# A change to a kernel

A Trainium2 kernel in raw Bass. Each change is traced through the code before it is run; then its result is given, and at the end why.

## The inputs

From the reference program:

~~~python
D_MODEL = 1024
BATCH = 1
SEQ = 1024
DEPTH = 1
CHUNK = 64
PLE_DIM = 256
D_CONV = D_MODEL
CONV_WIDTH = 31
D_POOL = D_MODEL
N_POOL_GROUPS = 4
POOL_GROUP = D_POOL // N_POOL_GROUPS
POOL_WINDOWS = (2, 4, 8, 16)
N_BRANCHES = 2
D_IN = 2 * D_CONV + D_POOL + N_BRANCHES * D_MODEL
N_EXPERTS = 64
TOP_K = 8
N_GROUPS = 8
TOPK_GROUPS = 4
D_EXPERT = 256
D_SHARED = 256
ROUTED_SCALE = 2.5
MOE_BLOCK = 128
NORM_EPS = 1e-6
kernel_name = 'hybrid_conv_pool_moe_block'
_drawn_inputs = setup_inputs
def setup_inputs(seed: int = 0) -> dict:
    key = jax.random.key(seed)
    ks = iter(jax.random.split(key, 40))
    L, D = DEPTH, D_MODEL
    def nrm(shape, scale):
        return jax.random.normal(next(ks), shape, jnp.float32) * scale
    def gain(shape):
        return 1.0 + nrm(shape, 0.05)
    return {
        'x': nrm((BATCH, SEQ, D), 1.0),
        'p': nrm((DEPTH, BATCH, SEQ, PLE_DIM), 1.0),
        'g_mix': gain((L, D)),
        'w_in': nrm((L, D, D_IN), D ** -0.5),
        'b_in': nrm((L, D_IN), 0.02),
        'w_dw': nrm((L, CONV_WIDTH, D_CONV), CONV_WIDTH ** -0.5),
        'b_dw': nrm((L, D_CONV), 0.02),
        'g_cln': gain((L, D_CONV)),
        'b_cln': nrm((L, D_CONV), 0.02),
        'w_conv_out': nrm((L, D_CONV, D), D_CONV ** -0.5),
        'b_conv_out': nrm((L, D), 0.02),
        'w_pool': nrm((L, N_POOL_GROUPS, POOL_GROUP, POOL_GROUP), POOL_GROUP ** -0.5),
        's_pool': 1.0 + nrm((L, D_POOL), 0.1),
        'w_out': nrm((L, D, D), D ** -0.5),
        'g_ffn': gain((L, D)),
        'w_router': nrm((L, D, N_EXPERTS), D ** -0.5),
        'b_router': nrm((L, N_EXPERTS), 0.01),
        'w_e_gate': nrm((L, N_EXPERTS, D, D_EXPERT), D ** -0.5),
        'w_e_up': nrm((L, N_EXPERTS, D, D_EXPERT), D ** -0.5),
        'w_e_down': nrm((L, N_EXPERTS, D_EXPERT, D), D_EXPERT ** -0.5),
        'w_s_gate': nrm((L, D, D_SHARED), D ** -0.5),
        'w_s_up': nrm((L, D, D_SHARED), D ** -0.5),
        'w_s_down': nrm((L, D_SHARED, D), D_SHARED ** -0.5),
        'g_ple': gain((L, D)),
        'w_ple_gate': nrm((L, D, D), D ** -0.5),
        'w_ple': nrm((L, PLE_DIM, D), PLE_DIM ** -0.5),
        'g_final': gain((D,)),
    }
def setup_inputs(seed=0):
    import zlib
    import numpy as np
    out = dict(_drawn_inputs(seed))
    spreads = {}
    factors = {'g_ple': 8.0}
    for name, (base, spread) in spreads.items():
        noise = np.random.default_rng([zlib.crc32(name.encode()), seed]).standard_normal(out[name].shape)
        drawn = base * np.exp(spread * noise) if base else spread * noise
        out[name] = __import__('jax').numpy.asarray(drawn.astype(out[name].dtype))
    for name, factor in factors.items():
        out[name] = (out[name] * factor).astype(out[name].dtype)
    return out
~~~

## The kernel

This version passes the check below. Parts that the changes do not touch are left out, as marked.

~~~python
import concourse.bass as bass
from concourse import mybir
from contextlib import ExitStack
import math
F32 = mybir.dt.float32
F32R = mybir.dt.float32r
I32 = mybir.dt.int32
U32 = mybir.dt.uint32
ALU = mybir.AluOpType
ACT = mybir.ActivationFunctionType
AX = mybir.AxisListType
P = 128
D = 1024
S = 1024
KC = D // P
HALF = 512
NH = S // HALF
# ... lines 18 to 20 left out
WINDOWS = (2, 4, 8, 16)
# ... lines 22 to 29 left out
E, GROUPS, TOP_GROUPS, TOP_K, FF = 64, 8, 4, 8, 256
# ... lines 31 to 33 left out
EX = E + 3
NT = S // P
TE, TK = NT * E, NT * TOP_K
LESS = 64
# ... lines 38 to 42 left out
def wait_at(eng, sem, value, gate):
    eng.wait_ge(sem, value)
    eng.sem_inc(gate, 1)
# ... lines 46 to 50 left out
    def at(self, name, offset, shape, dtype):
        size = 4 * math.prod(shape[1:])
        assert offset % 32 == 0 and offset + size <= self.top, (name, offset + size, self.top)
        t = self.nc.alloc_sbuf_tensor_at(name, shape, dtype, offset=self.base + offset)
        return t.ap() if hasattr(t, "ap") and callable(t.ap) else t[:]
KB = 1024
CONST = 0
RUN = 3840
# ... lines 59 to 73 left out
def dense_chunk(nc, ks, wh, wl, x_hi, x_lo, out, before=None):
    for i, k in enumerate(ks):
        if before:
            before(i)
        cols = slice(i * P, (i + 1) * P)
        for h in range(NH):
            t = slice(h * HALF, (h + 1) * HALF)
# ... lines 81 to 85 left out
def build(nc, i, out):
# ... lines 87 to 89 left out
    off = [CONST]
# ... lines 91 to 101 left out
    wcount = const("wcount", len(WINDOWS) * UPAD).rearrange("p (g t) -> p g t", g=len(WINDOWS))
    upper = const("upper", P)
# ... lines 104 to 110 stand in the diff
    w_hi = m.at("w_hi", W_HI, [P, 2, D], F32R)
    w_lo = m.at("w_lo", W_LO, [P, 2, D], F32R)
    gates = [ctx.enter_context(nc.semaphore(f"past_wait_{n}")) for n in ("sp", "pe", "pool", "act", "dve")]
    banks = [ctx.enter_context(nc.psum_tensor(f"bank{b}", [P, 2, HALF], F32)) for b in range(4)]
# ... lines 115 to 125 left out
    def split_weights(pool, n):
# ... lines 127 to 132 left out
        nc.gpsimd.tensor_tensor(w_lo[:, s], raw[:, s], w_hi[:, s], ALU.subtract).then_inc(w_split, 1)
# ... lines 134 to 141 left out
    with ExitStack() as c:
        sem = lambda n: first_sems.new(f"first_{n}")
# ... lines 144 to 159 left out
        def _(sp):
# ... lines 161 to 173 left out
        def _(pool):
# ... lines 175 to 189 left out
        def _(act):
# ... lines 191 to 204 left out
            for k in range(KC):
                act.wait_ge(scaled, k + 1)
                nc.scalar.copy(x_hi[:, k, :], ht[:, k % 2]).then_inc(rounded, 1)
# ... lines 208 to 212 left out
        def _(pe):
# ... lines 214 to 229 left out
            for n in range(1, FIRST):
                pe.wait_ge(w_split, n + 1)
                if n == 3:
                    pe.wait_ge(rooted, NH)
                dense_chunk(nc, range(KC), w_hi[:, n % 2], w_lo[:, n % 2], xu_hi, xu_lo, slots[n]).then_inc(done, 1)
        @block.vector
        def _(dve):
            dve.wait_ge(gains, 16 * len(early_small))
            for k in range(KC):
                dve.wait_ge(raw_rounded, k + 1)
                nc.vector.scalar_tensor_tensor(out=xu_lo[:, k, :], in0=res[:, k, :], scalar=g_mix[:, k:k + 1], in1=xu_hi[:, k, :],
                                               op0=ALU.mult, op1=ALU.subtract).then_inc(raw_low, 1)
# ... lines 242 to 248 left out
            dve.wait_ge(inverse, NH)
# ... lines 250 to 257 left out
            def split(k):
                dve.wait_ge(rounded, k + 1)
                nc.vector.tensor_tensor(x_lo[:, k, :], ht[:, k % 2], x_hi[:, k, :], ALU.subtract).then_inc(low, 1)
# ... lines 261 to 289 left out
    wp_raw = m.at("wp_raw", CONST + 4 * KB, [P, 4 * P], F32)
    wp_hi, wp_lo = m.at("wp_hi", CONST + 6 * KB, [P, 4 * P], F32R), m.at("wp_lo", CONST + 8 * KB, [P, 4 * P], F32R)
# ... lines 292 to 297 left out
    run_sq = m.at("run_sq", CONST + RUN, [P, S], F32)
    wr = m.at("wr", CONST + RUN + 4 * KB, [P, KC, E + 1], F32)
# ... lines 300 to 302 left out
    spare_d = [nc.dram_tensor(f"spare_rows{q}", (S + P, 8), I32).ap() for q in range(3)]
# ... lines 304 to 306 left out
    lane_at, block_at = [CONST + 6 * KB, FREE + 12 * KB, FREE + 92 * KB], [FREE + q * KB for q in (16, 22, 84)]
# ... lines 308 to 311 left out
    beyond_i = m.at("beyond_i", FREE + 22 * KB, [P, TE], I32)
# ... lines 313 to 325 left out
    table = m.at("table", CONST + 5376, [P, COLS], I32)
    score, sel, masked = (m.at(n, CONST + (4 + 2 * j) * KB, [P, TE], F32) for j, n in enumerate(("score", "sel", "masked")))
# ... lines 328 to 332 left out
    before, m1 = small("before", GROUPS * GROUPS), small("m1", E)
    ramp, own = small("ramp", LISTS + 1), small("own", 1)
    m2, dup, g_score, g_keep, g_pen = (small(n, E) for n in ("m2", "dup", "gsc", "keep", "pen"))
    top8, place_i, block_of, lane_of = small("top8", TK), small("place_i", TK, I32), small("block_of", TK), small("lane_of", TK)
    den, token, vacant = small("den", NT), small("token", NT), m.at("vacant", CONST + 6 * KB, [P, LISTS], F32)
    rt8, inv8 = small("rt8", NT), m.at("inv8", FREE + 31 * KB, [P, NT], F32)
    count, blocks_f, cum, slot_f = (small(n, EX) for n in ("count", "blocks", "cum", "slotf"))
    count_i = small("counti", EX, I32)
# ... lines 341 to 344 left out
    UP = 2 * FF * KC
    DOWN = FF // P * D
# ... lines 347 to 349 left out
    XK, FK = X_HI // KB, FREE // KB
# ... lines 351 to 354 left out
    dh = [spot("dn_hi0", XK + 56, DOWN, F32R), spot("dn_hi1", FK + 8, DOWN, F32R)]
    dl = [spot("dn_lo0", XK + 80, DOWN, F32R), spot("dn_lo1", FK + 16, DOWN, F32R)]
# ... lines 357 to 359 left out
    low_sum, g_sum = spot("low_sum", FK + 84, 2 * FF), spot("g_sum", FK + 86, 2 * FF)
    hid, sgm = spot("hid", FK + 72, FF), spot("sgm", FK + 73, FF)
    hth, htl = spot("hth", FK + 74, FF, F32R), spot("htl", FK + 75, FF, F32R)
    y = [spot("y0", FK + 76, D), spot("y1", FK + 88, D), spot("y2", FK + 92, D)]
    o8 = [FREE + 96 * KB]
    def room(name, n, dtype=F32):
# ... lines 366 to 371 stand in the diff
    assert o8[0] <= XG0
# ... lines 373 to 378 stand in the diff
    wg_lo = [spot(f"wg_lo{k}", w_rooms[k], D, F32R) for k in range(KC)]
# ... lines 380 to 391 left out
    g_row = m.at("g_row", CONST + 6 * KB, [P, D], F32)
    sum1, root1, inv1, sum2, root2, inv4 = (m.at(n, CONST + 5184 + 32 * q, [P, NT], F32)
                                            for q, n in enumerate(("sum1", "root1", "inv1", "sum2", "root2", "inv4")))
    G = len(WINDOWS)
    CO, OUT, END, ALL = IN_CHUNKS, IN_CHUNKS + KC, IN_CHUNKS + 2 * KC, IN_CHUNKS + 2 * KC + 4
    at = {kind_ch: n for n, kind_ch in enumerate(IN_ORDER)}
# ... lines 398 to 402 left out
    with ExitStack() as c:
        sem = mix_sem
        normed_last = sem("normed_last")
        read, glu, tap, padded, window = sem("read"), sem("glu"), sem("tap"), sem("padded"), sem("window")
# ... lines 407 to 411 left out
        wp_in, wp_rounded, wp_split = sem("wp_in"), sem("wp_rounded"), sem("wp_split")
# ... lines 413 to 419 left out
        sem = lambda n: sems.new(f"route_{n}")
# ... lines 421 to 433 left out
        sem = lambda n: sems.new(f"expert_{n}")
        gate_kept = sem("gate_kept")
        gu_in = [[sem(f"gu_in{s}_{p}") for p in range(PIECES)] for s in range(2)]
        dn_in = [sem("dn_in0"), sem("dn_in1")]
        gu_rounded, gu_split = sem("gu_rounded"), sem("gu_split")
        dn_rounded, dn_split = sem("dn_rounded"), sem("dn_split")
# ... lines 440 to 443 left out
        h_flipped, h_rounded, h_split, downed, y_read = (
# ... lines 445 to 451 stand in the diff
        acc1_in, acc0_in = [sem("acc1_in0"), sem("acc1_in1")], [sem("acc0_in0"), sem("acc0_in1")]
# ... lines 453 to 458 left out
        halves = [slice(h * HALF, (h + 1) * HALF) for h in range(NH)]
# ... lines 460 to 462 left out
        stored = lambda k: 32 * ROOM[:k].count(ROOM[k])
        lg3 = slots[3].rearrange("p (t e) -> p t e", t=NT)
        def plan_of(eng, e):
            _, values = nc.values_load_multi_w_load_instructions(
                plan[0:1, bass.ds(e, 1), :].rearrange("p a x -> p (a x)"), engines=[eng.engine], min_val=0, max_val=COLS - 2)
            return values
        def further(b, j):
            return nc.s_assert_within(b + j, 0, COLS - 2, skip_runtime_bounds_check_because=(
                "the experts' blocks are at most E + (S * TOP_K - 9 * (LESS + 1)) / LESS together"))
        @block.sync
        def _(sp):
            def load_group(g):
                if g:
                    sp.wait_ge(wp_split, g)
                sp.dma_start(wp_raw[:], i["w_pool"][:, g * 4 * P:(g + 1) * 4 * P]).then_inc(wp_in, 16)
# ... lines 478 to 499 left out
            for n in range(FIRST + 2, ALL):
                load_chunk(sp, n)
                if n == OUT:
                    sp.wait_ge(grouped, KC)
                    sp.dma_start(wr[:, :, 0:E], i["w_router"]).then_inc(wp_in, 16)
# ... lines 505 to 519 left out
            sp.dma_start(sdn_raw.rearrange("p (f n) -> p f n", n=D), i["w_s_down"].rearrange("f p n -> p f n")
                         ).then_inc(wp_in, 16)
# ... lines 522 to 524 left out
            pieces = [slice(p * PIECE, (p + 1) * PIECE) for p in range(PIECES)]
            sp.wait_ge(done, ALL)
            for e in range(2):
                for p, w in enumerate(pieces):
                    sp.dma_start(rg[e][:, w], i["w_gu"][e][:, w]).then_inc(gu_in[e][p], 16)
# ... lines 530 to 536 stand in the diff
            with sp.Fori(1, E // 2) as r:
                for s in range(2):
# ... lines 539 to 542 left out
                    wait_at(sp, dn_split, r * 4 + (2 * s - 2), g)
                    sp.dma_start(rd[1 - s][:], flat_row(i["w_dn"], r * 2 + (s - 1))).then_inc(dn_in[1 - s], 16)
            sp.wait_ge(dn_split, 2 * (E - 1))
# ... lines 546 to 562 left out
                sp.dma_start(out[n * P:(n + 1) * P, cols], out_t[n % 2][:, cols]).then_inc(out_stored[n % 2], 16)
            sp.wait_ge(wg_rounded, 1)
# ... lines 565 to 570 stand in the diff
                if n >= 3:
                    sp.wait_ge(out_made, n - 2)
                    store(n - 3, slice(0, D))
            for n in range(NT - 3, NT - 1):
                sp.wait_ge(out_made, n + 1)
                store(n, slice(0, D))
# ... lines 577 to 585 left out
        def _(pool):
# ... lines 587 to 603 left out
            def average(ch):
# ... lines 605 to 608 left out
                window_step(nc.gpsimd.tensor_tensor(mixed[:, ch], last[:, UPAD:], ub[:, UPAD:], ALU.subtract))
# ... lines 610 to 614 left out
            def split_group(g):
# ... lines 616 to 618 left out
                nc.gpsimd.tensor_tensor(wp_lo[:], wp_raw[:], wp_hi[:], ALU.subtract).then_inc(wp_split, 1)
                for k in range(2):
                    ch = 2 * g + k
                    pool.wait_ge(q_rounded, ch + 1)
                    nc.gpsimd.tensor_tensor(q_lo[:, k], mixed[:, ch], q_hi[:, k], ALU.subtract).then_inc(q_split, 1)
# ... lines 624 to 632 left out
            for n in range(FIRST + 1, END + 2):
# ... lines 634 to 652 left out
                if n == OUT + 1:
                    pool.wait_ge(grouped, KC)
                    nc.gpsimd.memset(wr[:, :, E:E + 1], 0.0)
                    pool.wait_ge(wp_in, 16 * (G + 1))
# ... lines 657 to 681 left out
            nc.gpsimd.memset(xg[0][:], 0.0).then_inc(emptied, 1)
            pool.wait_ge(gs_made, 2)
            pool.wait_ge(chosen, 1)
            nc.gpsimd.memset(xg[1][:], 0.0).then_inc(emptied, 1)
            pool.wait_ge(plan_made, 1)
            second = plan_of(pool, 1)[0]
            g = gates[2]
            def gather(q, b, count_sem, count, rows_read=None):
# ... lines 690 to 693 left out
                wait_at(pool, count_sem, count, g)
                nc.gpsimd.indirect_dma_start(xg[q][:], None, h2_d, bass.IndirectOffsetOnAxis(ap=cur[q][:], axis=0),
                                             bounds_check=S - 1, oob_is_err=False).then_inc(gathered[q], 16)
            def scatter(a, q, b):
                nc.gpsimd.tensor_copy(cur[3 + q][:], table[:, bass.ds(b, 1)]).then_inc(picked_y, 1)
                wait_at(pool, picked_y, b + 1, g)
                wait_at(pool, y_read, b + 2, g)
                nc.gpsimd.indirect_dma_start(acc_d[a], bass.IndirectOffsetOnAxis(ap=cur[3 + q][:], axis=0), y[q][:], None,
                                             bounds_check=S - 1, oob_is_err=False, compute_op=ALU.add).then_inc(scattered[q], 16)
            for q in range(3):
                pool.wait_ge(rows_out[q], 32 * ROOM.count(q))
            pool.wait_ge(gates_out, 16)
            pool.wait_ge(table_made, 1)
            pool.wait_ge(emptied, 2)
            gather(0, 0, picked, 1)
            gather(1, second, picked, 2)
            nc.gpsimd.memset(dh[1][:].bitcast(F32), 0.0).then_inc(emptied, 1)
            nc.gpsimd.memset(dl[1][:].bitcast(F32), 0.0).then_inc(emptied, 1)
            nc.gpsimd.memset(xg[2][:], 0.0).then_inc(emptied, 1)
            pool.wait_ge(emptied, 5)
            with pool.If(plan_of(pool, 0)[1] > 1):
# ... lines 715 to 717 left out
                                             ).then_inc(scattered[q], 16)
            pool.wait_ge(res_out[0], 16)
# ... lines 720 to 732 stand in the diff
                    with pool.If(more <= 1):
                        with pool.If(next_more > 1):
                            gather(2, further(b, 2), picked_x, behind + 1)
                    wait_at(pool, scattered[s], r * 16 + 16, g)
                    wait_at(pool, scattered[2], behind * 16 + 16, g)
                    scatter(s, s, b)
                    with pool.If(more > 1):
                        with pool.Fori(1, more) as j:
                            bj = further(b, j)
                            with pool.If(j < more - 1):
                                wait_at(pool, gathered[2], (behind + j) * 16, g)
                                gather(2, further(bj, 1), picked_x, behind + j + 1, bj + 2)
                            with pool.If(j >= more - 1):
                                with pool.If(next_more > 1):
                                    wait_at(pool, gathered[2], (behind + j) * 16, g)
                                    gather(2, further(bj, 2), picked_x, behind + j + 1, bj + 2)
# ... lines 749 to 755 stand in the diff
            pool.sem_inc(acc_ready, 1)
            scatter(0, 0, b)
# ... lines 758 to 760 left out
            pool.sem_inc(acc_ready, 1)
        @block.tensor
        def _(pe):
# ... lines 764 to 781 left out
            def total_of(src, slot, signal):
                for h in range(NH):
                    t = slice(h * HALF, (h + 1) * HALF)
                    last = nc.tensor.matmul(slots[slot][:, t], ones[:], src[:, t], start=True, stop=True)
                last.then_inc(signal, 1)
            def group(g):
# ... lines 788 to 792 left out
                for oc in range(2):
# ... lines 794 to 796 left out
                    for k in range(2):
                        cols = slice(k * 256 + oc * P, k * 256 + oc * P + P)
                        for h in range(NH):
                            t = slice(h * HALF, (h + 1) * HALF)
# ... lines 801 to 824 left out
            def logits(k):
# ... lines 826 to 828 left out
                for h in range(NH):
                    t = slice(h * HALF, (h + 1) * HALF)
                    nc.tensor.matmul(slots[2][0:E + 1, t], wr[:, k, :], res1[:, k, t], start=(k == 0), stop=False)
            def sum_of_squares(src, last):
                for h in range(NH):
                    t = slice(h * HALF, (h + 1) * HALF)
                    mm = nc.tensor.matmul(slots[2][0:E + 1, t], pick[:], src[:, t], start=False, stop=last)
# ... lines 836 to 943 left out
            def flip_less():
                for k in range(KC):
                    last = nc.tensor.transpose(X_L[:, k], xg[2][0:LESS, k * P:(k + 1) * P], ident[0:LESS, 0:LESS])
                last.then_inc(flipped, 1)
            def up_less(s):
                for k in range(KC):
                    x, w = slice(k * P, (k + 1) * P), slice(k * 2 * FF, (k + 1) * 2 * FF)
# ... lines 951 to 953 left out
            def flip_hidden(b):
                wait_at(pe, hidden, b + 1, g)
                for f in range(FF // P):
                    last = nc.tensor.transpose(H_T[:, f * P:(f + 1) * P], hid[:, f * P:(f + 1) * P], ident[:])
                last.then_inc(h_flipped, 1)
            def up_high(q, s, k):
                x, w = slice(k * P, (k + 1) * P), slice(k * 2 * FF, (k + 1) * 2 * FF)
                nc.tensor.matmul(G_P[q], xh[q][:, x], gh[s][:, w], start=(k == 0), stop=False)
                return nc.tensor.matmul(G_P[q], xh[q][:, x], gl[s][:, w], start=False, stop=(k == KC - 1))
            def up_low(q, s, k):
                x, w = slice(k * P, (k + 1) * P), slice(k * 2 * FF, (k + 1) * 2 * FF)
                nc.tensor.matmul(G_P[q], xl[q][:, x], gh[s][:, w], start=False, stop=False)
            def up(q, s, ks):
                for k in ks:
# ... lines 968 to 970 left out
                    if not k:
# ... lines 972 to 992 stand in the diff
            pe.wait_ge(gathered[0], 16)
            flip_rows(0)
            pe.wait_ge(sd_read, KC - 1)
            pe.wait_ge(emptied, 4)
# ... lines 997 to 1003 stand in the diff
                    wait_at(pe, gu_split, r * 8 + (4 * s + 2), g)
# ... lines 1005 to 1008 left out
                    with pe.If(more > 1):
# ... lines 1010 to 1017 stand in the diff
                            flip_hidden(bj)
                            wait_at(pe, x_split, bj + 2, g)
                            up_less(s)
# ... lines 1021 to 1028 stand in the diff
                for k in range(PLE // P):
                    x = slice(k * S + n * P, k * S + (n + 1) * P)
                    for h in range(NH):
                        w = slice(2 * S + k * D + h * HALF, 2 * S + k * D + (h + 1) * HALF)
# ... lines 1033 to 1044 left out
            def gate_product(n):
# ... lines 1046 to 1050 left out
                for h in range(NH):
                    o, t = slots[n % 2][:, halves[h]], halves[h]
                    for k in range(KC):
# ... lines 1054 to 1057 left out
                        x = slice(k * P, (k + 1) * P)
                        nc.tensor.matmul(o, xt_hi[n % 2][:, x], wg_hi[k][:, t], start=(k == 0), stop=False)
# ... lines 1060 to 1072 stand in the diff
            embed(7)
            for n in range(NT):
                gate_product(n)
        @block.scalar
        def _(act):
# ... lines 1078 to 1099 left out
            def round_group(g):
                act.wait_ge(wp_in, 16 * (g + 1))
# ... lines 1102 to 1105 left out
                nc.scalar.copy(wp_hi[:], wp_raw[:]).then_inc(wp_rounded, 1)
                for k in range(2):
                    ch = 2 * g + k
                    act.wait_ge(window, pool_steps[ch + 1])
                    nc.scalar.copy(q_hi[:, k], mixed[:, ch]).then_inc(q_rounded, 1)
# ... lines 1111 to 1121 left out
            act.sem_inc(read, FIRST)
# ... lines 1123 to 1155 left out
            for k in range(KC):
                act.wait_ge(swished, k + 1)
                nc.scalar.copy(x_hi[:, k, :], conv[:, k]).then_inc(a_rounded, 1)
            take(6)
            take(7)
            for ch in range(KC):
                act.wait_ge(merged, ch + 1)
                nc.scalar.copy(y_hi[:, ch, :], mixed[:, ch]).then_inc(y_rounded, 1)
            for s in range(2):
                act.wait_ge(staged[s], 16 * KC)
            def keep_rows(k):
# ... lines 1167 to 1169 left out
                nc.scalar.copy(x1_cols[k][:], row_slot(k)).then_inc(rows_kept, 1)
# ... lines 1171 to 1177 left out
            for k in range(KC):
# ... lines 1179 to 1182 left out
                if k >= 6:
                    act.wait_ge(rows_out[k - 6], 32 * ROOM.count(k - 6))
# ... lines 1185 to 1190 left out
            nc.scalar.copy(lg[0:E + 1, :], slots[2][0:E + 1, :]).then_inc(lg_out, 1)
# ... lines 1192 to 1196 left out
            def take_up(c):
                act.wait_ge(done, END + c + 1)
                nc.scalar.copy((gs[0][:], us[:, 0], gs[1][:], us[:, 1])[c], slots[c % 2]).then_inc(shared_read, 1)
            def round_weights(n):
# ... lines 1201 to 1204 left out
                nc.scalar.copy(w_hi[:, s], raw[:, s]).then_inc(w_rounded, 1)
# ... lines 1206 to 1210 left out
            def shared_round(f):
                act.wait_ge(us_made, f + 1)
                nc.scalar.copy(sh_hi[:, f], us[:, f]).then_inc(sh_rounded, 1)
# ... lines 1214 to 1218 left out
            nc.scalar.copy(inv2[:], slots[3]).then_inc(inv_kept, 1)
            take_up(0)
            round_weights(END + 2)
            act.wait_ge(rows_out[2], 32 * ROOM.count(2))
            take_up(1)
            round_weights(END + 3)
            act.wait_ge(wp_in, 16 * (G + 2))
            nc.scalar.copy(sdn_hi[:], sdn_raw[:]).then_inc(sdn_rounded, 1)
# ... lines 1227 to 1251 left out
            def round_rows(q, b):
                wait_at(act, flipped, b + 2, g)
                nc.scalar.copy(xh[q][:], X_T).then_inc(x_rounded, 1)
            def round_less(b):
                wait_at(act, flipped, b + 2, g)
                nc.scalar.copy(x_both[:, :, 0:LESS], X_L).then_inc(x_rounded, 1)
            def keep_lows(b):
                wait_at(act, upped, b + 1, g)
                nc.scalar.copy(low_sum[0:LESS, :], G_P[2][LESS:P, :]).then_inc(lows_kept, 1)
            def swish_less(n):
                wait_at(act, folded, n, g)
                nc.scalar.activation(sgm[0:LESS, :], g_sum[0:LESS, 0:FF], ACT.Silu, scale=gate[2][0:LESS, 0:1]).then_inc(swished_g, 1)
            def round_hidden(b):
                wait_at(act, h_flipped, b + 1, g)
                nc.scalar.copy(hth[:], H_T).then_inc(h_rounded, 1)
            def swish_gate(q, b):
# ... lines 1268 to 1276 stand in the diff
            def round_down(s, p):
# ... lines 1278 to 1283 stand in the diff
                if p:
                    keep_shared(4 + p)
            act.wait_ge(flipped, 1)
            nc.scalar.copy(xh[0][:], X_T).then_inc(x_rounded, 1)
            act.wait_ge(res_out[0], 16)
# ... lines 1289 to 1295 stand in the diff
                            round_up(1 - s, p)
                    round_rows(1 - s, b)
# ... lines 1298 to 1302 left out
                    swish_gate(s, b)
                    with act.If(more > 1):
# ... lines 1305 to 1311 stand in the diff
                            round_hidden(bj)
                            wait_at(act, gate_kept, bj + 1, g)
                            keep_lows(bj)
                            swish_less(behind + j)
# ... lines 1316 to 1322 stand in the diff
            def read_embedding(n):
                act.wait_ge(ple_done, n + 1)
                nc.scalar.copy(ple[n][:], slots[n % 2]).then_inc(ple_read, 1)
# ... lines 1326 to 1344 left out
            def round_tokens(n):
# ... lines 1346 to 1348 left out
                nc.scalar.copy(xt_hi[n % 2][:], slots[3]).then_inc(xt_rounded, 1)
            def gate_sigmoid(n, h):
                act.wait_ge(gate_done, 2 * n + h + 1)
                act.wait_ge(inverted1, n + 1)
                if n >= 2:
# ... lines 1354 to 1364 stand in the diff
            round_tokens(0)
# ... lines 1366 to 1385 left out
        def _(dve):
            nc.vector.memset(a_buf[:, :, 0:PAD], 0.0).then_inc(tap, 1)
            dve.sem_inc(glu, 1)
# ... lines 1389 to 1433 left out
            for k in range(KC):
                dve.wait_ge(a_rounded, k + 1)
                nc.vector.tensor_tensor(x_lo[:, k, :], conv[:, k], x_hi[:, k, :], ALU.subtract).then_inc(a_low, 1)
            dve.wait_ge(grouped, KC)
            for ch in range(KC):
# ... lines 1439 to 1446 left out
                nc.vector.tensor_tensor(y_lo[:, ch, :], mixed[:, ch], y_hi[:, ch, :], ALU.subtract).then_inc(y_low, 1)
# ... lines 1448 to 1455 left out
            for ch in range(KC):
# ... lines 1457 to 1460 left out
                if ch >= 6:
                    dve.wait_ge(rows_out[ch - 6], 32 * ROOM.count(ch - 6))
                nc.vector.scalar_tensor_tensor(out=x_lo[:, ch, :], in0=res1[:, ch, :], scalar=g_ffn[:, ch:ch + 1],
                                               in1=x_hi[:, ch, :], op0=ALU.mult, op1=ALU.subtract).then_inc(h_low, 1)
# ... lines 1465 to 1468 left out
            def step(ins):
                n_rt[0] += 1
                ins.then_inc(rt, 1)
                dve.wait_ge(rt, n_rt[0])
# ... lines 1473 to 1483 left out
            def split_low(n):
                dve.wait_ge(w_rounded, n + 1)
                v.tensor_tensor(w_lo[:, n % 2], raw[:, n % 2], w_hi[:, n % 2], ALU.subtract).then_inc(w_split, 1)
# ... lines 1487 to 1512 left out
            for t in range(NT):
                e, k = slice(t * E, (t + 1) * E), slice(t * TOP_K, (t + 1) * TOP_K)
                last = v.max(top8[:, k], masked[:, e])
            step(last)
            for t in range(NT):
                e, k = slice(t * E, (t + 1) * E), slice(t * TOP_K, (t + 1) * TOP_K)
# ... lines 1519 to 1521 left out
            dve.sem_inc(chosen, 1)
# ... lines 1523 to 1538 left out
            def split_shared(f):
                dve.wait_ge(sh_rounded, f + 1)
                v.tensor_tensor(sh_lo[:, f], us[:, f], sh_hi[:, f], ALU.subtract).then_inc(sh_split[f], 1)
# ... lines 1542 to 1548 left out
            step(v.memset(count[:], 1.0))
            step(v.tensor_tensor(count[:, 0:E], sel[:, (NT - 1) * E:], tot[:, (NT - 1) * E:], ALU.add))
            step(v.tensor_scalar(count_i[:], count[:], float(LESS - 1), None, ALU.add))
            step(v.tensor_scalar(count_i[:], count_i[:], 6, None, ALU.logical_shift_right))
            step(v.tensor_copy(blocks_f[:], count_i[:]))
            step(v.tensor_scalar(blocks_f[:], blocks_f[:], -1.0, 1.0, ALU.add, ALU.max))
            step(v.memset(slot_f[:], 1.0))
            step(v.tensor_tensor_scan(cum[:], slot_f[:], blocks_f[:], 0.0, ALU.mult, ALU.add))
            step(v.tensor_tensor(cum[:], cum[:], blocks_f[:], ALU.subtract))
# ... lines 1558 to 1561 left out
            step(v.scalar_tensor_tensor(out=sel[:], in0=flags[0][:], scalar=float(P - LESS), in1=sel[:], op0=ALU.mult, op1=ALU.add))
# ... lines 1563 to 1565 left out
            for t in range(NT):
                e, k = slice(t * E, (t + 1) * E), slice(t * TOP_K, (t + 1) * TOP_K)
# ... lines 1568 to 1575 left out
            v.tensor_tensor(sdn_lo[:], sdn_raw[:], sdn_hi[:], ALU.subtract).then_inc(sdn_split, 1)
            split_shared(0)
            shared_gate(1)
            for n in range(NT):
                if n >= HOTS:
                    dve.wait_ge(listed, n - HOTS + 1)
                mine = slice(n * TOP_K, (n + 1) * TOP_K)
# ... lines 1583 to 1587 left out
                if n == 1:
                    shared_product(1)
# ... lines 1590 to 1595 stand in the diff
            step(v.tensor_scalar(blocks_f[:], blocks_f[:], -1.0, None, ALU.add))
            step(v.tensor_tensor_scan(count[:], slot_f[:], blocks_f[:], 0.0, ALU.mult, ALU.add))
            step(v.tensor_tensor(count[:], count[:], blocks_f[:], ALU.subtract))
            step(v.tensor_copy(plan[:, :, 2], count[:]))
            dve.sem_inc(plan_made, 1)
# ... lines 1601 to 1609 left out
            def split_rows(q, b, e):
# ... lines 1611 to 1615 left out
                nc.vector.tensor_tensor(xl[q][:], X_T, xh[q][:], ALU.subtract).then_inc(x_split, 1)
            def split_less(b, e):
# ... lines 1618 to 1622 left out
                nc.vector.tensor_tensor(x_both[:, :, LESS:P], X_L, x_both[:, :, 0:LESS], ALU.subtract).then_inc(x_split, 1)
            def fold(n):
                wait_at(dve, lows_kept, n, g)
                nc.vector.tensor_tensor(g_sum[0:LESS, :], G_P[2][0:LESS, :], low_sum[0:LESS, :], ALU.add).then_inc(folded, 1)
            def hide_less(b):
# ... lines 1628 to 1636 stand in the diff
                nc.vector.scalar_tensor_tensor(out=hid[:], in0=G_P[q][:, FF:2 * FF], scalar=gate[q][:, 1:2], in1=sgm[:],
                                               op0=ALU.mult, op1=ALU.mult).then_inc(hidden, 1)
            def split_up(s, p, count):
                w = slice(p * PIECE, (p + 1) * PIECE)
                wait_at(dve, gu_rounded, count, g)
# ... lines 1642 to 1648 stand in the diff
            for p in range(PIECES):
                split_up(0, p, p + 1)
# ... lines 1651 to 1653 left out
            nc.vector.tensor_tensor(xl[0][:], X_T, xh[0][:], ALU.subtract).then_inc(x_split, 1)
            dve.wait_ge(res_out[1], 16)
# ... lines 1656 to 1664 stand in the diff
                    with dve.If(more > 1):
                        split_less(b + 1, e)
                    for p in range(2, 4):
# ... lines 1668 to 1682 stand in the diff
                                       op0=ALU.mult, op1=ALU.subtract).then_inc(wg_split, 1)
            for k in range(6):
# ... lines 1685 to 1689 left out
            def split_tokens(n):
# ... lines 1691 to 1693 left out
                v.tensor_tensor(xt_lo[n % 2][:], slots[3], xt_hi[n % 2][:], ALU.subtract).then_inc(xt_split, 1)
# ... lines 1695 to 1697 left out
            def add_embedding(n):
                for h, t in enumerate(halves):
                    dve.wait_ge(sig_made, 2 * n + h + 1)
                    v.tensor_tensor(sig_t[n % 2][:, t], sig_t[n % 2][:, t], ple[n][:, t], ALU.mult).then_inc(ple_mixed, 1)
# ... lines 1702 to 1707 stand in the diff
                if n >= 2:
                    dve.wait_ge(out_stored[n % 2], 16 * (n // 2))
# ... lines 1710 to 1716 stand in the diff
            split_gate(6)
            split_gate(7)
# ... lines 1719 to 1733 left out
def lay_out(v):
# ... lines 1735 to 1750 left out
    o["g_final"] = c(np.broadcast_to(v["g_final"], (P, D)))
# ... lines 1752 to 1775 left out
~~~

## The check

Each version is built for the chip and then run in the instruction-level simulator with its race detector on. The run must end, and the outputs must be finite and agree with the reference within bounds. A version can fail by a data race, a semaphore race, a deadlock, NaN or inf, wrong values, a read of memory that it has not written, or a refusal by the build. The simulator fills memory that was never written with NaN and refuses most reads of bytes that still belong to an earlier tile.

## Change 1, to the kernel above

~~~diff
--- before.py
+++ after.py
@@ -104,7 +104,7 @@
     pick = const("pick", E + 1)
     rbias = const("c_b_router", E)
     assert off[0] <= CONST + RUN
-    plan = m.at("plan", CONST + 4 * KB, [P, EX * 4], I32).rearrange("p (e x) -> p e x", x=4)
+    plan = m.at("plan", CONST + RUN, [P, EX * 5], I32).rearrange("p (e x) -> p e x", x=5)
     x_hi = m.at("x_hi", X_HI, [P, KC, S], F32R)
     x_lo = m.at("x_lo", X_LO, [P, KC, S], F32R)
     raw = m.at("w_raw", W_RAW, [P, 2, D], F32)
@@ -366,6 +366,8 @@
         t = m.at(name, o8[0], [P, n], dtype)
         o8[0] += (4 * n + 31) // 32 * 32
         return t
+    y_under = m.at("y_under", CONST + 6 * KB, [P, D], F32)
+    hth_both = hth.rearrange("p (f c) -> p f c", f=FF // P)
     xg = [m.at("xg0", XG0, [P, D + GATES], F32)] + [room(f"xg{q}", D + GATES) for q in (1, 2)]
     gate = [room(f"gate{q}", 2) for q in range(3)]
     cur = [room(f"cur{q}", 1, I32) for q in range(6)]
@@ -373,6 +375,7 @@
     X_T, Y_P, H_T = slots[0], slots[2], slots[3][:, 0:FF]
     X_L = slots[0][:, 0:KC * LESS].rearrange("p (k c) -> p k c", k=KC)
     G_P = [slots[1][:, 0:2 * FF], slots[1][:, 2 * FF:4 * FF], slots[3][:, 2 * FF:4 * FF]]
+    H_L = H_T.rearrange("p (f c) -> p f c", f=FF // P)
     LAST = E
     w_rooms = [XK + 64 + 4 * k for k in range(4)] + [XK + 4 * k for k in range(4)]
     wg_raw = [spot(f"wg_raw{k}", w_rooms[k], D) for k in range(KC)]
@@ -445,7 +448,7 @@
             sem(n) for n in ("h_flipped", "h_rounded", "h_split", "downed", "y_read"))
         scattered = [sem(f"scattered{q}") for q in range(3)]
         plan_made, emptied = sem("plan_made"), sem("emptied")
-        lows_kept, folded = sem("lows_kept"), sem("folded")
+        lows_kept, folded, y_lows = sem("lows_kept"), sem("folded"), sem("y_lows")
         sem = lambda n: sems.new(f"last_{n}")
         wg_in, wg_rounded, wg_split = sem("wg_in"), sem("wg_rounded"), sem("wg_split")
         ple_done, ple_read, acc_ready = sem("ple_done"), sem("ple_read"), sem("acc_ready")
@@ -530,7 +533,6 @@
                 if not e:
                     sp.dma_start(rd[0][:], i["w_dn"][0]).then_inc(dn_in[0], 16)
             sp.wait_ge(table_made, 1)
-            sp.dma_start(g_row[:], i["g_final"]).then_inc(wp_in, 16)
             for n in range(NT):
                 sp.wait_ge(sd_read, n + 1)
                 sp.dma_start(acc_d[1][n * P:(n + 1) * P, :], shared_row[:, n, :]).then_inc(res_out[min(n, 2)], 16)
@@ -565,6 +567,7 @@
             for load in (load_acc1, load_acc0):
                 for n in range(2):
                     load(n)
+            sp.dma_start(g_row[:], i["g_final"]).then_inc(wp_in, 16)
             for n in range(2, NT):
                 load_acc1(n)
                 load_acc0(n)
@@ -720,13 +723,15 @@
             pool.wait_ge(res_out[1], 16)
             pool.wait_ge(res_out[2], 16 * (KC - 2))
             pool.wait_ge(sd_read, KC)
+            nc.gpsimd.memset(y[1][:], 0.0).then_inc(emptied, 1)
+            pool.wait_ge(emptied, 6)
             nc.gpsimd.memset(hid[:], 0.0).then_inc(hidden, 1)
             pool.wait_ge(flipped, 1)
             gather(0, plan_of(pool, 2)[0], picked, 3, 1)
             with pool.Fori(0, E // 2) as r:
                 for s in range(2):
                     e = r * 2 + s
-                    b, more, behind, ahead = plan_of(pool, e)
+                    b, more, behind, ahead, _ = plan_of(pool, e)
                     next_more = plan_of(pool, e + 1)[1]
                     wait_at(pool, gathered[1 - s], (r + (1 + s)) * 16, g)
                     gather(1 - s, ahead, picked, e + 4, b + 2)
@@ -749,7 +754,7 @@
                             wait_at(pool, scattered[1 - s], r * 16 + (16 * s + 16), g)
                             wait_at(pool, scattered[2], (behind + j) * 16, g)
                             scatter(1 - s, 2, bj)
-            b, _, behind, _ = plan_of(pool, LAST)
+            b, _, behind, _, _ = plan_of(pool, LAST)
             pool.wait_ge(scattered[0], 16 * (E // 2 + 1))
             wait_at(pool, scattered[2], behind * 16 + 16, g)
             pool.wait_ge(scattered[1], 16 * (E // 2 + 1))
@@ -972,21 +977,22 @@
                         up_low(q, s, k)
                 if k == KC - 1:
                     last.then_inc(upped, 1)
-            def down(b, s):
-                wait_at(pe, h_rounded, b + 1, g)
+            def down(b, s, weights, rows_64):
+                def term(x, w, start, stop):
+                    for h in range(NH):
+                        o = Y_P[:, h * HALF:(h + 1) * HALF]
+                        for f in range(FF // P):
+                            mm = nc.tensor.matmul(o, x[:, f * P:(f + 1) * P], w[:, f * D + h * HALF:f * D + (h + 1) * HALF],
+                                                  start=start and f == 0, stop=stop and f == FF // P - 1)
+                    return mm
+                wait_at(pe, dn_rounded, weights, g)
+                wait_at(pe, h_split, b + 2, g)
                 wait_at(pe, y_read, b + 1, g)
-                for h in range(NH):
-                    o = Y_P[:, h * HALF:(h + 1) * HALF]
-                    for f in range(FF // P):
-                        x, w = slice(f * P, (f + 1) * P), slice(f * D + h * HALF, f * D + (h + 1) * HALF)
-                        nc.tensor.matmul(o, hth[:, x], dh[s][:, w], start=(f == 0), stop=False)
-                        nc.tensor.matmul(o, hth[:, x], dl[s][:, w], start=False, stop=False)
-                    if h == 0:
-                        wait_at(pe, h_split, b + 2, g)
-                    for f in range(FF // P):
-                        x, w = slice(f * P, (f + 1) * P), slice(f * D + h * HALF, f * D + (h + 1) * HALF)
-                        last = nc.tensor.matmul(o, htl[:, x], dh[s][:, w], start=False, stop=(f == 1))
-                last.then_inc(downed, 1)
+                term(hth, dh[s], True, False)
+                with pe.If(rows_64 <= 1):
+                    term(htl, dh[s], False, False)
+                wait_at(pe, dn_split, weights, g)
+                term(hth, dl[s], False, True).then_inc(downed, 1)
             for n in range(5, KC):
                 shared_down(n, 0)
                 shared_down(n, 1)
@@ -997,7 +1003,7 @@
             with pe.Fori(0, E // 2) as r:
                 for s in range(2):
                     e = r * 2 + s
-                    b, more, behind, _ = plan_of(pe, e)
+                    b, more, behind, _, more_last = plan_of(pe, e)
                     wait_at(pe, gathered[1 - s], (r + (1 + s)) * 16, g)
                     wait_at(pe, x_split, b + 1, g)
                     flip_rows(1 - s)
@@ -1010,8 +1016,7 @@
                         wait_at(pe, gathered[2], (behind + 1) * 16, g)
                         wait_at(pe, x_split, b + 2, g)
                         flip_less()
-                    wait_at(pe, dn_split, e * 2 + 2, g)
-                    down(b, 1 - s)
+                    down(b, 1 - s, e * 2 + 2, more_last)
                     with pe.If(more > 1):
                         with pe.Fori(1, more) as j:
                             bj = further(b, j)
@@ -1021,8 +1026,7 @@
                             with pe.If(j < more - 1):
                                 wait_at(pe, gathered[2], (behind + j + 1) * 16, g)
                                 flip_less()
-                            wait_at(pe, dn_split, e * 2 + 4, g)
-                            down(bj, s)
+                            down(bj, s, e * 2 + 4, j)
             def embed(n):
                 if n >= 2:
                     pe.wait_ge(ple_read, n - 1)
@@ -1060,13 +1064,12 @@
                         nc.tensor.matmul(o, xt_lo[n % 2][:, x], wg_hi[k][:, t], start=False, stop=False)
                         last = nc.tensor.matmul(o, xt_hi[n % 2][:, x], wg_lo[k][:, t], start=False, stop=(k == KC - 1))
                     last.then_inc(gate_done, 1)
-            b = plan_of(pe, LAST)[0]
+            b, _, _, _, more_last = plan_of(pe, LAST)
             flip_hidden(b)
             wait_at(pe, x_split, b + 1, g)
             pe.wait_ge(gu_split, 4 * (E + 1))
             embed(0)
-            pe.wait_ge(dn_split, 2 * E + 2)
-            down(b, 1)
+            down(b, 1, 2 * E + 2, more_last)
             for n in range(1, KC - 1):
                 embed(n)
             flip_tokens(0)
@@ -1268,9 +1271,12 @@
                 wait_at(act, gate_kept, b + 1, g)
                 wait_at(act, upped, b + 1, g)
                 nc.scalar.activation(sgm[:], G_P[q][:, 0:FF], ACT.Silu, scale=gate[q][:, 0:1]).then_inc(swished_g, 1)
-            def read_y(q, b):
+            def read_y(q, b, rows_64):
                 wait_at(act, downed, b + 1, g)
-                nc.scalar.copy(y[q][:], Y_P).then_inc(y_read, 1)
+                with act.If(rows_64 <= 1):
+                    nc.scalar.copy(y[q][:], Y_P).then_inc(y_read, 1)
+                with act.If(rows_64 > 1):
+                    nc.scalar.copy(y_under[0:LESS, :], Y_P[LESS:P, :]).then_inc(y_lows, 1)
             def round_up(s, p):
                 w = slice(p * PIECE, (p + 1) * PIECE)
                 nc.scalar.copy(gh[s][:, w], rg[s][:, w]).then_inc(gu_rounded, 1)
@@ -1278,6 +1284,7 @@
                 w = slice(p * PIECE, (p + 1) * PIECE)
                 nc.scalar.copy(dh[s][:, w], rd[s][:, w]).then_inc(dn_rounded, 1)
             act.sem_inc(y_read, 1)
+            act.sem_inc(dn_rounded, 2)
             for p in range(PIECES):
                 act.wait_ge(gu_in[0][p], 16)
                 round_up(0, p)
@@ -1289,7 +1296,7 @@
             with act.Fori(0, E // 2) as r:
                 for s in range(2):
                     e = r * 2 + s
-                    b, more, behind, _ = plan_of(act, e)
+                    b, more, behind, _, more_last = plan_of(act, e)
                     def round_next(ps):
                         for p in ps:
                             wait_at(act, gu_in[1 - s][p], (r + (1 + s)) * 16, g)
@@ -1305,7 +1312,7 @@
                         round_less(b + 1)
                     round_next(range(2, PIECES))
                     wait_at(act, scattered[s], r * 16 + 16, g)
-                    read_y(s, b)
+                    read_y(s, b, more_last)
                     with act.If(more > 1):
                         with act.Fori(1, more) as j:
                             bj = further(b, j)
@@ -1316,7 +1323,7 @@
                             with act.If(j < more - 1):
                                 round_less(bj + 1)
                             wait_at(act, scattered[2], (behind + j) * 16, g)
-                            read_y(2, bj)
+                            read_y(2, bj, j)
             def round_gate(k):
                 act.wait_ge(wg_in, 16 * KC)
                 nc.scalar.mul(wg_hi[k][:], wg_raw[k][:], g_ple[:, k:k + 1]).then_inc(wg_rounded, 1)
@@ -1354,11 +1361,11 @@
                     act.wait_ge(added2, 2 * (n - 1))
                 nc.scalar.activation(sig_t[n % 2][:, halves[h]], slots[n % 2][:, halves[h]], ACT.Sigmoid, scale=inv1[:, n:n + 1]
                                      ).then_inc(sig_made, 1)
-            b = plan_of(act, LAST)[0]
+            b, _, _, _, more_last = plan_of(act, LAST)
             round_hidden(b)
             read_embedding(0)
             act.wait_ge(scattered[0], 16 * (E // 2 + 1))
-            read_y(0, b)
+            read_y(0, b, more_last)
             for n in range(1, 7):
                 round_gate(n - 1)
                 read_embedding(n)
@@ -1590,6 +1597,8 @@
                 if n == 2:
                     split_shared(1)
             step(v.tensor_copy(plan[:, :, 1], blocks_f[:]))
+            step(v.memset(plan[:, 0:1, 4], 1))
+            step(v.tensor_copy(plan[:, 1:EX, 4], blocks_f[:, 0:EX - 1]))
             step(v.tensor_copy(plan[:, :, 0], cum[:]))
             step(v.tensor_copy(plan[:, 0:E, 3], cum[:, 3:EX]))
             step(v.memset(plan[:, E:, 3], 0))
@@ -1628,9 +1637,16 @@
                 wait_at(dve, swished_g, b + 1, g)
                 nc.vector.scalar_tensor_tensor(out=hid[0:LESS, :], in0=g_sum[0:LESS, FF:2 * FF], scalar=gate[2][0:LESS, 1:2],
                                                in1=sgm[0:LESS, :], op0=ALU.mult, op1=ALU.mult).then_inc(hidden, 1)
-            def split_hidden(b):
+            def split_hidden(b, rows_64):
                 wait_at(dve, h_rounded, b + 1, g)
-                nc.vector.tensor_tensor(htl[:], H_T, hth[:], ALU.subtract).then_inc(h_split, 1)
+                with dve.If(rows_64 <= 1):
+                    nc.vector.tensor_tensor(htl[:], H_T, hth[:], ALU.subtract).then_inc(h_split, 1)
+                with dve.If(rows_64 > 1):
+                    nc.vector.tensor_tensor(hth_both[:, :, LESS:P], H_L[:, :, 0:LESS], hth_both[:, :, 0:LESS], ALU.subtract
+                                            ).then_inc(h_split, 1)
+            def fold_y(q, n):
+                wait_at(dve, y_lows, n, g)
+                nc.vector.tensor_tensor(y[q][0:LESS, :], Y_P[0:LESS, :], y_under[0:LESS, :], ALU.add).then_inc(y_read, 1)
             def hide(q, b):
                 wait_at(dve, swished_g, b + 1, g)
                 wait_at(dve, gate_kept, b + 1, g)
@@ -1642,7 +1658,7 @@
                 nc.vector.tensor_tensor(gl[s][:, w], rg[s][:, w], gh[s][:, w], ALU.subtract).then_inc(gu_split, 1)
             def split_down(s, p, count):
                 w = slice(p * PIECE, (p + 1) * PIECE)
-                wait_at(dve, dn_rounded, count, g)
+                wait_at(dve, dn_rounded, count + 2, g)
                 nc.vector.tensor_tensor(dl[s][:, w], rd[s][:, w], dh[s][:, w], ALU.subtract).then_inc(dn_split, 1)
             dve.sem_inc(h_split, 1)
             dve.sem_inc(dn_split, 2)
@@ -1656,9 +1672,9 @@
             with dve.Fori(0, E // 2) as r:
                 for s in range(2):
                     e = r * 2 + s
-                    b, more, behind, _ = plan_of(dve, e)
+                    b, more, behind, _, more_last = plan_of(dve, e)
                     split_rows(1 - s, b, e + 1)
-                    split_hidden(b)
+                    split_hidden(b, more_last)
                     for p in range(2):
                         split_up(1 - s, p, r * 8 + (4 * s + 5 + p))
                     hide(s, b)
@@ -1668,15 +1684,22 @@
                         split_up(1 - s, p, r * 8 + (4 * s + 5 + p))
                     for p in range(DOWN // PIECE):
                         split_down(s, p, e * 2 + (p + 1))
+                    with dve.If(more_last > 1):
+                        fold_y(s, behind)
                     with dve.If(more > 1):
                         with dve.Fori(1, more) as j:
                             bj = further(b, j)
-                            split_hidden(bj)
+                            split_hidden(bj, j)
                             fold(behind + j)
                             hide_less(bj)
                             with dve.If(j < more - 1):
                                 split_less(bj + 1, e)
-            split_hidden(plan_of(dve, LAST)[0])
+                            with dve.If(j > 1):
+                                fold_y(2, further(behind, j - 1))
+            b, _, behind, _, more_last = plan_of(dve, LAST)
+            split_hidden(b, more_last)
+            with dve.If(more_last > 1):
+                fold_y(0, behind)
             def split_gate(k):
                 dve.wait_ge(wg_rounded, k + 1)
                 v.scalar_tensor_tensor(out=wg_lo[k][:], in0=wg_raw[k][:], scalar=g_ple[:, k:k + 1], in1=wg_hi[k][:],
@@ -1702,6 +1725,8 @@
                     dve.wait_ge(ple_mixed, 2 * n + h + 1)
                     v.tensor_tensor(x_row[n % ROWS][:, t], x_row[n % ROWS][:, t], sig_t[n % 2][:, t], ALU.add).then_inc(added2, 1)
             def finish(n):
+                if n == 0:
+                    dve.wait_ge(wp_in, 16 * (G + 3))
                 dve.wait_ge(rooted2, n + 1)
                 v.reciprocal(inv4[:, n:n + 1], root2[:, n:n + 1]).then_inc(inverted2, 1)
                 dve.wait_ge(inverted2, n + 1)
@@ -1710,7 +1735,6 @@
                 for t in halves if n == NT - 1 else [slice(0, D)]:
                     v.scalar_tensor_tensor(out=out_t[n % 2][:, t], in0=x_row[n % ROWS][:, t], scalar=inv4[:, n:n + 1], in1=g_row[:, t],
                                            op0=ALU.mult, op1=ALU.mult).then_inc(out_made, 1)
-            dve.wait_ge(wp_in, 16 * (G + 3))
             make_row(0)
             make_row(1)
             split_tokens(0)
~~~

### Trace

1. The hunks, in order.
- `plan`: moves from byte 4096 to `CONST + RUN` = 3840, five columns.
- New `y_under` at `CONST + 6 * KB`; views `hth_both`, `H_L`; semaphore `y_lows`.
- SP: the `g_row` load (`wp_in`) moves behind the first accumulator loads.
- Pool: memset of `y[1]`, `emptied` to 6; five-value unpacking.
- PE: `down` takes `weights`, `rows_64`; waits on `dn_rounded`, `h_split`, `y_read`, `dn_split`; the `htl` term is conditional.
- ACT: `read_y` branches; `dn_rounded` starts 2 higher.
- DVE: plan column 4; `split_hidden` branches; new `fold_y`; `split_down` waits `count + 2`; the `wp_in` wait moves into `finish(0)`.

2. `plan` space. EX = 67, so 67 × 5 × 4 = 1340 bytes, 3840 to 5180. `sum1` starts at 5184 and `table` at 5376, so four bytes stay free above; 3840 is a multiple of 32. Bytes 4096 upward were plan's already. Bytes 3840 to 4095 belong to `run_sq`, whose 4 KiB also cover the old plan, `table` and `score`. Since `score` overlays `run_sq` and the DVE routing chain writes plan after it, `run_sq` is finished by then. Column 3 of the diff context, columns 0, 1, 2 and the new 4 are all written for 67 rows before `plan_made`. `max_val=COLS - 2` bounds a block count as it does column 1.

3. Meaning of `rows_64`. `down(b, 1 - s)` handles the last block of expert e − 1, one block late. Column 4 of row e is `blocks_f[e-1]`, copied before `blocks_f` is decremented. It exceeds 1 exactly when that last block was a 64-row extra. In the inner loop, `down(bj, s)` handles block bj − 1 of expert e: j = 1 is the 128-row first block, j ≥ 2 an extra one. `j > 1` matches. Row 0 gets 1: the dummy block takes the full path.

4. `y_lows` counts. `behind` is the exclusive sum of (blocks − 1). Take expert 0 with 3 blocks, expert 1 with 1. ACT increments `y_lows` at e=0, j=2 (value 1), then at e=1's `read_y(s, b, more_last=3)` (value 2). DVE waits `behind + j - 1` = 0+2−1 = 1, then `behind` of e=1 = 2. Each extra block gives one increment, in order, so the numbers agree; LAST follows the same rule.

5. `y_read`. Each block gets one increment, from ACT or from `fold_y`. Can two engines be racing to the same value? The increment for step b needs `downed` ≥ b+1, and `down(b)` waits `y_read` ≥ b+1, the increment of step b − 1. The chain is serial, so each value has one source.

6. `dn_rounded`. Offset 2 by `act.sem_inc`. PE at e waits 2e+2: the offset plus two pieces for each of experts 0..e−1; the weights of e−1 sit in `dh[1-s]`. Inner waits 2e+4 include expert e. LAST waits 130 = 2 + 128. DVE `split_down` at e, p waits 2e+p+1+2. The waits inside `round_down` and its calls are left out. `dn_split` keeps its old values and is now waited before the `dl` term only. At e=0 `dh[1]`, `dl[1]` come from Pool's memsets, held by `pe.wait_ge(emptied, 4)`.

7. Cycle check. At step e, PE `down(b)` needs `h_split` b+2 (DVE's `split_hidden`, early in the trip) and `y_read` b+1. `fold_y(s, behind)` comes after `split_down(s, ·)`, which needs ACT's `round_down` for expert e; ACT's `read_y` needs `downed` b+1, which of the down weights needs only those of e − 1. No loop forms. Inner trip j: DVE runs `split_hidden(bj)`, `fold`, `hide_less`, `split_less(bj+1)`, `fold_y`. PE issues `flip_less` before `down(bj)`, and ACT `round_less(bj+1)` before `read_y`, so `split_less` completes without the fold. Next trip's `flip_hidden` needs `hidden`, made before the fold. Progress holds.

8. Packed `hth`. ACT copies all of `H_T` into `hth`; DVE, after `h_rounded` b+1, overwrites columns 64..127 of each half with lows of columns 0..63. PE now waits `h_split` before its first matmul, which orders that write. The next ACT write of `hth` against PE's reads: the final term reads `hth` and carries `downed`; `round_hidden(b+1)` follows `read_y(b)` on ACT, which waits `downed` b+1. Numerically, rows 0..63 get hi·(dh+dl), rows 64..127 lo·(dh+dl); their sum is right. `start` falls on f == 0 for each half, each its own bank.

9. `Y_P` in PSUM. ACT reads partitions 64..127, DVE reads 0..63 after `y_lows`; PE rewrites after DVE's `y_read`, which follows ACT's read. The operand forms repeat `keep_lows` and `fold`: one PSUM input, a partition shift from 64 to 0 on ACT, SBUF input and output at partition 0. `y_under` against the next ACT write: that waits `downed`, which follows `y_read` from the fold.

10. `y[q]` written by DVE. Is the earlier scatter from `y[q]` finished? ACT waits `scattered[s]` or `scattered[2]` before `read_y`, then increments `y_lows`, so the fold inherits the order. The scatter reads all 128 partitions while the fold writes 64. `y[0]` is fully written at e=0 (`more_last` = 1). `y[2]` is fully written at j=1 before any j=2 fold. `y[1]` at e=1 may be folded first, hence the memset. Is the memset ordered before ACT or DVE write `y[1]`? Pool waits `emptied` 6, then memsets `hid` with `hidden`; PE's `flip_hidden(0)` waits that, and everything at e=1 follows. Is `y[1]`'s region (FK+88..92) free? The memset comes after `res_out` and `sd_read` waits, the same point at which `hid` is cleared; `block_at` (84 to ~) and `lane_at` (92) are done with at `table_made`. Lines 715 to 718, which prime `scattered`, are partly left out; a priming DMA that reads `y[q]` there would be unordered with the memset, which the printed lines cannot show. The indirect form printed there ends in `scattered[q]`, and its source is not visible.

11. `emptied` reaching 6. Waits at 2 and 5 come earlier; Pool passes 5 before the sixth increment. PE's wait for 4 is met by the fourth of in-order Pool increments as before.

12. `g_row` over `y_under`. Both sit at 6 KiB. The load must follow the last `fold_y(0)`. SP issues it after `load_acc0(0..1)`, whose waits are left out; Pool's second `acc_ready` increment follows `scatter(0, 0, b)`, which waits `y_read` b+2, the last fold. Loading `acc_d[0]` correctly requires that scatter, so the order exists in any version that passes. `finish(0)` waits `wp_in` 16(G+3), the same count, with no other `wp_in` DMA in flight. `finish(0)` needs rows 0 to 2; SP issues their loads and `g_row` before its first `out_made` wait, so no cycle. First ACT write to `y_under` against `vacant`, `sel`, `lane_at[0]`: the old `g_row` load needed `table_made`; Pool waits it before the first gather, which precedes every `downed`.

13. Weighing. No certain fault appears. The riskiest new accesses are the `g_row` load over `y_under`, closed by the `y_read` b+2 wait in the last scatter, and the `y[1]` memset, closed forward by `emptied` 6 and `hidden`. Remaining risk: register use for five plan values plus extra `If` blocks, and ACT's sequencer increment on `dn_rounded`, which precedes every copy that increments it. The forecast is a pass.

Verdict before the run: it passes the check (chance of passing: 66 in 100).

### Result

The version passed the check. It also gave the right result on a Trainium2 chip.

## Why change 1 passed

A near version read memory that it had not written, or went out of bounds:

~~~text
RuntimeError: Attempt to read data for sbuf tensor y1_670 (id: 159) accessed memory that's potentially conflicting with
  - shared_row_610 (line 54, 
~~~

From that version to this one:

~~~diff
--- before.py
+++ after.py
@@ -724,4 +724,6 @@
             pool.wait_ge(res_out[2], 16 * (KC - 2))
             pool.wait_ge(sd_read, KC)
+            nc.gpsimd.memset(y[1][:], 0.0).then_inc(emptied, 1)
+            pool.wait_ge(emptied, 6)
             nc.gpsimd.memset(hid[:], 0.0).then_inc(hidden, 1)
             pool.wait_ge(flipped, 1)
~~~

The weakest point is the scatter source `y[1]`. `scatter` hands the whole tile, `y[q][:]`, to the indirect DMA. Before the change `read_y` filled all 128 partitions every time. Now a 64-row block goes through `fold_y`, which writes only `y[q][0:LESS, :]`.

`y[0]` is first written in full at e=0, since `plan[:, 0:1, 4]` is 1. `y[2]` is first written in full at j=1. `y[1]` is first written at e=1, with `more_last` equal to expert 0's block count. When that count exceeds 1, partitions 64 to 127 have never been written as `y1`.

The rule comes from the simulator: it refuses most reads of bytes that still belong to an earlier tile. The message names that pair, `y1_670` against `shared_row_610`; the reader is likely the scatter at e=1.

`nc.gpsimd.memset(y[1][:], 0.0)` claims all 128 partitions, after the `res_out` and `sd_read` waits of the `shared_row` stores. `pool.wait_ge(emptied, 6)` puts it ahead of the `hid` memset, whose `hidden` increment gates `flip_hidden`, `downed` and every later write of `y[1]`.

On a chip the stale rows are likely vacant lanes skipped by `bounds_check=S - 1, oob_is_err=False`; no chip run of the near version is shown.

The trace in hindsight. The forecast was right. Step 10 decided it: `fold_y` writes 64 partitions, the scatter names 128, and `y[1]` can meet a fold first. Two of its side remarks are false, without effect on the verdict. Step 2 says that bytes 4096 upward were plan's already, but the old `plan` ended at 4096 + 67 × 4 × 4 = 5168, so bytes 5168 to 5179 are new to it; they lie inside `run_sq` and below `sum1`. Step 6 speaks of left-out waits inside `round_down`, but its two-line body stands in the diff and holds no wait; only its calls are left out.

Step 10 looked for earlier owners of the region among `block_at` and `lane_at` and missed `shared_row`, which the message names; the `res_out` waits it cited are the likely cover. Steps 2, 6, 10 and 12 rested on left-out lines: the end of `run_sq`, the waits before the `round_down` calls, the priming of `scattered`, the `load_acc0` waits. The pass settles, for these inputs, the register doubt, the `g_row` load over `y_under` and the priming doubt.

To carry over. When a new branch writes only part of a tile that a DMA reads whole, find the first use of each buffer in the rotation and check that every partition has been written under that name, after the earlier tenant's readers have finished.
